# A change to a kernel

A Trainium2 kernel in raw Bass. Each change is traced through the code before it is run; then its result is given, and at the end why.

## The inputs

From the reference program:

~~~python
D_MODEL = 1024
BATCH = 1
SEQ = 1024
DEPTH = 1
DEC_BATCH = 8
DEC_SEQ = 8
PAST_LEN = 4096
PAGE_SIZE = 128
HEAD_DIM = 64
W_A = D_MODEL // 2
W_B = D_MODEL // 4
W_C = D_MODEL // 4
W_MIX = W_A + W_B + W_C
H_A = W_A // HEAD_DIM
KV_A = 2
REP_A = H_A // KV_A
Q_COLS = H_A * HEAD_DIM
KV_COLS = KV_A * HEAD_DIM
L_CMP = 32
SEL_BLOCK = 64
TOP_K = 16
N_LOCAL_FORCED = 2
FORCE_SCORE = 1.0e4
WINDOW = 512
WIN_QBLK = 128
SEL_QBLK = 64
CONV_B = 31
GN_GROUPS = 4
CONV_C = 4
LRU_BLOCKS = 4
LRU_BW = W_C // LRU_BLOCKS
LRU_C = 8.0
NUM_BUCKETS = 32
MAX_DISTANCE = 128
SM_SCALE = HEAD_DIM ** -0.5
EPS = 1e-6
NEG = -1e30
_SIZES = (Q_COLS, KV_COLS, KV_COLS, KV_COLS, KV_COLS, KV_COLS, KV_COLS, 3 * H_A, W_A, 2 * W_B, W_B, W_C, W_C)
D_IN = Q_COLS + 6 * KV_COLS + 3 * H_A + W_A + 3 * W_B + 2 * W_C
kernel_name = 'hymba_nsa_conformer_rglru_step'
~~~

The reference program's inputs, by name, type and shape:

~~~text
x_prompt: float32 [1, 1024, 1024]
x_sample: float32 [8, 8, 1024]
cache_cmp_k: float32 [1, 320, 128, 2, 64]
cache_cmp_v: float32 [1, 320, 128, 2, 64]
cache_sel_k: float32 [1, 320, 128, 2, 64]
cache_sel_v: float32 [1, 320, 128, 2, 64]
cache_win_k: float32 [1, 8, 512, 2, 64]
cache_win_v: float32 [1, 8, 512, 2, 64]
state_conv_b: float32 [1, 8, 30, 256]
state_conv_c: float32 [1, 8, 3, 256]
state_rglru: float32 [1, 8, 256]
page_table: int32 [8, 32]
rel_bias: float32 [32, 8]
g_pre: float32 [1, 1024]
g_post: float32 [1, 1024]
w_in: float32 [1, 1024, 3096]
w_out: float32 [1, 1024, 1024]
w_cmp_k: float32 [1, 32, 64]
w_cmp_v: float32 [1, 32, 64]
conv_b_w: float32 [1, 31, 256]
conv_b_b: float32 [1, 256]
gn_gain: float32 [1, 256]
gn_bias: float32 [1, 256]
w_pw_b: float32 [1, 256, 256]
conv_c_w: float32 [1, 4, 256]
conv_c_b: float32 [1, 256]
w_lru_a: float32 [1, 4, 64, 64]
b_lru_a: float32 [1, 256]
w_lru_x: float32 [1, 4, 64, 64]
b_lru_x: float32 [1, 256]
lru_lambda: float32 [1, 256]
~~~

## The kernel

This version passes the check below. Parts that the changes do not touch are left out, as marked.

~~~python
from contextlib import ExitStack
import numpy as np
import concourse.bass as bass
from concourse import mybir
F32 = mybir.dt.float32
I32 = mybir.dt.int32
ALU = mybir.AluOpType
ACT = mybir.ActivationFunctionType
X = mybir.AxisListType.X
P = 128
D = 1024
T = 1024
NB = 8
DS = 8
S = NB * DS
TOK = T + S
NT = T // P
KD = D // P
HD = 64
G = 2
R = 4
# ... lines 22 to 29 left out
NCB = PAST // L_CMP
# ... lines 31 to 127 left out
def program(nc, dram, outs, scratch):
    with ExitStack() as ctx:
# ... lines 130 to 142 left out
        FREE = at["proj"] + 6 * TOK
# ... lines 144 to 161 left out
        ident = c_("ident")
# ... lines 163 to 179 left out
        late = sb("late", [P, 1536])
# ... lines 181 to 191 left out
        PS = ctx.enter_context(nc.psum_tensor("PS", [P, 8 * 512], F32))
        def bank(b, n=1):
            return PS[:, 512 * b:512 * (b + n)]
# ... lines 195 to 216 left out
        SEM = {}
# ... lines 218 to 242 left out
        def act_strip(act):
            act.wait_ge(startup_evac, 4)
            act.dma_start(scratch["strip"], strip[0:H, :].rearrange("h (o c) -> h o c", o=1).to_broadcast([H, P, SKEW])).then_inc(strip_out, 16)
# ... lines 246 to 273 left out
        def pool_compress(pool):
            pool.wait_ge(rows_ready, 1)
            pool.wait_ge(ld_x[8], 16)
            for n in range(2 * NB):
                src = dram["cmp_k"] if n < NB else dram["cmp_v"]
                if n == NB:
                    pool.wait_ge(k_compressed, 1)
                    pool.dma_start(wcmp, dram["w_cmp_v"].to_broadcast([P, L_CMP * HD])).then_inc(ld_wcmp_v, 16)
# ... lines 282 to 286 left out
        def act_startup(act):
# ... lines 288 to 291 left out
            def loads():
                for u in range(4):
                    act.dma_start(rel[u * BUCKETS:(u + 1) * BUCKETS, 0:H], dram["rel_bias"]).then_inc(ld_rel, 16)
                act.dma_start(rel[:, H:2 * H], dram["rel_bias"][BUCKETS - 1:BUCKETS, :].to_broadcast([P, H])).then_inc(ld_rel, 16)
# ... lines 296 to 300 left out
                act.dma_start(wcmp, dram["w_cmp_k"].to_broadcast([P, L_CMP * HD])).then_inc(ld_wcmp, 16)
                act.dma_start(cwb[:, :], dram["w_small"]).then_inc(ld_wbc, 16)
                act.dma_start(w_gate[:, :, :], dram["w_gate"]).then_inc(ld_wc, 16)
            for n in range(9):
# ... lines 305 to 307 left out
                act.activation(late[0:rows, 0:D], xn[0:rows, n, :], ACT.Square, accum_out=ssq[0:rows, n:n + 1]).then_inc(sq_done, 1)
                act.wait_ge(sq_done, n + 1)
                act.activation(rstd[0:rows, n:n + 1], ssq[0:rows, n:n + 1], ACT.Sqrt, scale=1.0 / D, bias=eps[0:rows, :]).then_inc(rms, 1)
                if n == 4:
                    loads()
        def act_tables(act):
# ... lines 314 to 319 left out
            act.activation(strip[0:H, :], b[0:H, 0:SKEW], ACT.Copy, scale=-1.0).then_inc(startup_evac, 1)
# ... lines 321 to 363 left out
        def act_softplus(act):
# ... lines 365 to 367 left out
            act.activation(spl[:, 2:4], spl[:, 0:2], ACT.Exp, scale=-1.0).then_inc(a_done, 1)
# ... lines 369 to 371 left out
        def act_gates(act, k0, k1):
            for k, (c, t0, n) in enumerate(CC + CC):
                if k0 <= k < k1:
# ... lines 375 to 377 left out
                    bias = p_("b_a" if k < 6 else "b_x", c)
                    act.activation(dst, mail_bank(m)[:, 0:n], ACT.Sigmoid, bias=bias).then_inc(taken[m % 2], 1)
# ... lines 380 to 382 left out
        def act_decay(act, step):
            for c in range(2):
                if step == 0:
                    act.wait_ge(scan_in, c + 1)
                    act.activation(i_gate[c], r_gate(c), ACT.Tanh, scale=spl[:, 10 + c:11 + c]).then_inc(a_done, 1)
                    act.drain()
                    act.activation(r_gate(c), r_gate(c), ACT.Exp, scale=spl[:, 12 + c:13 + c]).then_inc(a_done, 1)
# ... lines 390 to 400 left out
        def act_swish(act):
            for c in range(2):
                act.wait_ge(norm_done, 6 + 3 * (c + 1))
                act.activation(conv[c], conv[c], ACT.Silu, scale=p_("gn_gain", c), bias=p_("gn_bias", c)).then_inc(silu_n, 1)
# ... lines 405 to 448 left out
        def dve_startup(dve):
            def scale(n):
# ... lines 451 to 504 left out
        def dve_xc(dve):
            for s in range(2):
                dve.wait_ge(proj_sb[s], PORDER.index(2) + 1)
# ... lines 508 to 615 left out
        def pe_tables(pe):
# ... lines 617 to 630 left out
            for c in range(2):
                for a in range(2):
                    last = pe.transpose(b[:, 240 * c + 120 * a:240 * c + 120 * (a + 1)],
                                        states[0:120, 256 * a + c * P:256 * a + (c + 1) * P], ident[0:120, 0:120])
# ... lines 635 to 644 left out
        def pe_startup(pe):
            pe.wait_ge(ld_cst, 16)
            def turn(n, h):
                pe.wait_ge(x_scaled, n + 1)
                rows = P if n < NT else S
# ... lines 650 to 652 left out
                for k in range(4):
                    kk = 4 * h + k
                    last = pe.transpose(bank(6 + m % 2)[:, k * P:k * P + rows], xn[0:rows, n, kk * P:(kk + 1) * P], ident[0:rows, 0:rows])
                last.then_inc(x_turned, 1)
            def chunk(s, j, between):
                t0, n = CHUNKS[j]
                for k in range(KD):
# ... lines 660 to 663 left out
                    last = pe.matmul(bank(3 * s + j)[:, 0:n], ring[:, s, k * P:(k + 1) * P], xT[:, k, t0:t0 + n], start=(k == 0), stop=(k == KD - 1))
# ... lines 665 to 677 left out
        def pe_project(pe, n, q0=0, q1=6):
            for q in range(q0, q1):
# ... lines 680 to 684 left out
                for k in range(KD):
                    last = pe.matmul(bank(3 * s + j)[:, 0:w], ring[:, s, k * P:(k + 1) * P],
# ... lines 687 to 689 left out
        def pe_states_c(pe):
            for s in range(2):
                pe.wait_ge(proj_sb[s], PORDER.index(2) + 1)
            b = mail_bank(M_STC)
            bank_free(pe, M_STC)
            for c in range(2):
                x = proj[:, XC + c, :]
                pe.transpose(b[0:3, c * P:(c + 1) * P], x[:, T - 3:T], ident)
                last = pe.transpose(b[0:S, 256 + c * P:256 + (c + 1) * P], x[:, T:], ident)
            post(pe, M_STC, last)
        def pe_states_b(pe):
# ... lines 701 to 703 left out
            for c in range(2):
                pe.transpose(b[0:CB_W - 1, c * P:(c + 1) * P], uu[c][:, T - CB_W + 1:T], ident)
                last = pe.transpose(b[0:S, 256 + c * P:256 + (c + 1) * P], uu[c][:, T:], ident)
            post(pe, M_STB, last)
        def pe_gates(pe, k0, k1):
            if k0 == 0:
                pe.wait_ge(ld_wbc, 16)
                pe.wait_ge(uc_done, 1)
            for k, (c, t0, n) in list(enumerate(CC + CC))[k0:k1]:
# ... lines 713 to 715 left out
        def pe_mean(pe, k0, k1):
            pe.wait_ge(conv_done, 2)
            for k, (c, t0, n) in list(enumerate(CC))[k0:k1]:
# ... lines 719 to 721 left out
        def pe_var(pe, k0, k1):
            for k, (c, t0, n) in list(enumerate(CC))[k0:k1]:
# ... lines 724 to 735 left out
        def pe_last_states(pe):
# ... lines 737 to 739 left out
            for c in range(2):
                last = pe.transpose(mail_bank(m)[0:1 + NB, c * P:(c + 1) * P], i_gate[c][:, T - 1::DS], ident)
            post(pe, m, last)
        def pe_branch_gates(pe):
            pe.wait_ge(ld_wc, 16)
            pe.wait_ge(pads_done, 2)
            for j, (t0, n) in enumerate(CHUNKS):
# ... lines 747 to 753 left out
        def pe_turn_gates(pe):
            bank_free(pe, M_GT)
            pe.wait_ge(gates_sb, 3)
            for n in range(NT + 1):
                w = P if n < NT else S
                last = pe.matmul(mail_bank(M_GT)[0:w, n * 3 * H:(n + 1) * 3 * H], gates_t[:, n * P:n * P + w], c_("fold"), start=True, stop=True)
            post(pe, M_GT, last)
        def carve(a, n):
            return MAIN[:, a:a + n]
        X0 = at["xT"]
        NAT = [VS, VW, KC, VC, KS, KW]
        nat = carve(X0, 6 * 9 * P).rearrange("p (s n c) -> p s n c", s=6, n=9)
        oraw = carve(X0 + 2 * 9 * P, 2 * 4 * 512).rearrange("p (b c n) -> p b c n", b=2, c=4)
        a1 = X0 + 6 * 9 * P
        ptc = carve(a1, NT * G * P).rearrange("p (i g q) -> p i g q", i=NT, g=G)
        prob = carve(a1 + 2048, 4 * 512).rearrange("p (b g n) -> p b g n", b=2, g=G)
        probt = carve(a1 + 4096, 4 * 512).rearrange("p (b g n) -> p b g n", b=2, g=G)
        vb = carve(a1 + 6144, R * P).rearrange("p (r c) -> p r c", r=R)
        oo = carve(a1 + 6656, 2 * R * P).rearrange("p (b n) -> p b n", b=2)
        peaks_p = carve(a1 + 7680, 64).rearrange("p (b u) -> p b u", b=2)
# ... lines 774 to 780 stand in the diff
        vd = carve(X0, 2 * PAST).rearrange("p (b n) -> p b n", b=2)
        selectors = carve(at["proj"] + 2 * TOK, 4 * 3 * P)
        NEW = PAST
        NEW_W = PAST + 3 * DS
        SN = PAST + 4 * DS + WIN
        sd = carve(X0 + 8192, SN)
        a2 = X0 + 8192 + SN
        ptd2 = carve(a2, 2 * 512).rearrange("p (b n) -> p b n", b=2)
        assert a2 + 1024 <= FREE
# ... lines 790 to 792 left out
        kct = late[:, 0:NB * P]
        scd = late[:, NB * P:NB * P + 4 * P].rearrange("p (a n) -> p a n", a=4)
# ... lines 795 to 802 left out
        halves = carve(a1 + 8016, 256)
        pair4 = halves.rearrange("p (a n) -> p a n", a=4)
        kcn_flat = kcn[:, :, :].rearrange("p b c -> p (b c)")
        qbd = kcn_flat[:, 0:NB * Q].rearrange("p (b q) -> p b q", b=NB)
        vnt = kcn_flat[:, NB * Q:NB * Q + NB * 2 * DS]
        mask2 = kcn_flat[:, 640:768]
        osb, osb1 = kcn_flat[:, 768:896], kcn_flat[:, 896:960]
        gd = sb("gd", [P, 4, 3])
        sm = sb("sm", [P, 48])
        sms = [sm[:, :], proj_flat[:, (QT + 3) * TOK:(QT + 3) * TOK + 48]]
# ... lines 813 to 819 stand in the diff
            assert n not in SEM
            SEM[n] = sem(n)
        nat_sb = [sem("nat_act"), sem("nat_dve")]
        kw_ld, vw_ld, dp_sb, dv = [[sem(f"{n}{b}") for b in range(2)] for n in "kw_ld vw_ld dp_sb dv".split()]
        kd_ld, vd_ld = [[sem(f"{n}{b}") for b in range(4)] for n in "kd_ld vd_ld".split()]
        ld_wo = [sem("ld_wo0"), sem("ld_wo1")]
        xo_ld, y_st = [sem(f"xo_ld{b}") for b in range(3)], [sem(f"y_st{b}") for b in range(3)]
        def wait_projections(eng, i=NPROJ // 2):
            for s in range(2):
                eng.wait_ge(proj_sb[s], i)
        def pe_natural(pe):
            wait_projections(pe)
            for n in range(9):
                w = P if n < NT else S
# ... lines 834 to 836 left out
                for s, c in enumerate(NAT):
                    last = pe.transpose(b[0:w, s * P:(s + 1) * P], proj[:, c, n * P:n * P + w], ident)
                last.then_inc(SEM["nat_ps"], 1)
        NAT_DVE = [5, 7]
        def natural(eng, copy, mine):
            for j, n in enumerate(mine):
                w = P if n < NT else S
# ... lines 844 to 846 left out
        def nat_bank(n):
            return bank(2 * (n % 3), 2)
# ... lines 849 to 858 left out
        def sp_natural(sp):
            for k, key in enumerate(("win_k", "win_v")):
                sp.dma_start(outs[11 + 2 * k][0, :, 0:WIN - DS].rearrange("b w g d -> b w (g d)"), dram[key][:, DS:, :]).then_inc(out_done, 16)
            wait_natural(sp)
            for s, o in ((2, 2), (3, 4), (4, 6), (0, 8)):
                sp.dma_start(outs[o][0, 0].rearrange("(n p) g d -> p n (g d)", p=P), nat[:, s, 0:NT, :]).then_inc(SEM["nat_out"], 16)
                sp.dma_start(outs[o + 1][0].rearrange("b t g d -> (b t) (g d)"), nat[0:S, s, 8, :]).then_inc(SEM["nat_out"], 16)
            for s, o in ((5, 10), (1, 12)):
                sp.dma_start(outs[o][0, 0].rearrange("(n p) g d -> p n (g d)", p=P), nat[:, s, NT - WIN // P:NT, :]).then_inc(SEM["nat_out"], 16)
                sp.dma_start(outs[o + 1][0, :, WIN - DS:].rearrange("b t g d -> b t (g d)"), nat[0:S, s, 8, :]).then_inc(SEM["nat_out"], 16)
        def dve_prompt_blocks(dve):
            wait_projections(dve, 8)
            q = proj[:, QT:QT + R, :]
            dve.tensor_scalar(q[:, :, 0:T], q[:, :, 0:T], -HD ** -0.5, None, ALU.mult)
            dve.tensor_scalar(q[:, :, T:], q[:, :, T:], HD ** -0.5, None, ALU.mult)
            dve.memset(kcb, 0.0)
            for k, (c, w) in enumerate(((KC, "wk"), (VC, "wv"))):
                wb = p_(w, 0, L_CMP).rearrange("p (o j) -> p o j", o=1).to_broadcast([P, T // L_CMP, L_CMP])
# ... lines 877 to 880 left out
                dve.tensor_reduce(kcs[:, k, :], prod, X, ALU.add)
            dve.drain()
            for g in range(G):
                dve.tensor_scalar(kcb[g * HD:(g + 1) * HD, g * 32:(g + 1) * 32], kcs[g * HD:(g + 1) * HD, 0, :], -1.0, None, ALU.mult)
            dve.tensor_copy(vc4.rearrange("p (r n) -> p r n", r=R), kcs[:, 1:2, :].to_broadcast([P, R, 32]))
            dve.drain().then_inc(SEM["kc_ready"], 1)
        def pe_prompt_blocks(pe):
            pe.wait_ge(SEM["kc_ready"], 1)
            bank_free(pe, M_VC)
            post(pe, M_VC, pe.transpose(mail_bank(M_VC)[:, 0:P], vc4, ident))
        def pe_prompt_scores(pe, m):
            bank_free(pe, m)
            s = mail_bank(m).rearrange("p (i r n) -> p i r n", i=2, r=R)
            for j in range(2):
                i = 2 * (m - M_PC) + j
                for r in range(R):
# ... lines 897 to 901 left out
        def dve_prompt_scores(dve, m):
            o = sc.rearrange("p (i g r n) -> p i g r n", i=NT, r=R, g=G)
            posted(dve, m)
            for j in range(2):
                i = 2 * (m - M_PC) + j
                s = mail_bank(m)[:, j * 256:(j + 1) * 256].rearrange("p (r g n) -> p g r n", r=R, g=G)
                b = cbias[:, :, 28 - 4 * i:60 - 4 * i].rearrange("p (g r) n -> p g r n", g=G)
                last = dve.tensor_tensor(o[:, i], s, b, ALU.add)
            last.then_inc(taken[m % 2], 1)
        def dve_prompt_cmp(dve):
            dve.wait_ge(taken[(M_PC + 3) % 2], (M_PC + 3) // 2 + 1)
            rows = sc.rearrange("p (h n) -> p h n", n=32)
            spread = lambda x: x.rearrange("p (h o) -> p h o", o=1).to_broadcast([P, 64, 32])
            dve.drain()
            dve.tensor_reduce(mc, rows, X, ALU.max)
# ... lines 917 to 920 left out
        def dve_prompt_norm(dve):
            rows = sc.rearrange("p (h n) -> p h n", n=32)
            spread = lambda x: x.rearrange("p (h o) -> p h o", o=1).to_broadcast([P, 64, 32])
            dve.wait_ge(SEM["cmp_exp"], 1)
            dve.tensor_reduce(lc, rows, X, ALU.add)
# ... lines 926 to 934 left out
        def act_prompt_exp(act):
            act.wait_ge(SEM["cmp_max"], 1)
            act.activation(sc, sc, ACT.Exp).then_inc(SEM["cmp_exp"], 1)
        def pe_prompt_turn(pe):
            pe.wait_ge(SEM["cmp_p"], 1)
            wait_natural(pe)
            for k in range(2 * NT):
                last = pe.transpose(bank(0, 4)[:, k * P:(k + 1) * P], sc[:, k * P:(k + 1) * P], ident)
            last.then_inc(SEM["cmp_pt_ps"], 1)
        def act_prompt_turn(act):
            act.wait_ge(SEM["cmp_pt_ps"], 1)
            flat = ptc.rearrange("p i g q -> p (i g q)")
            for h in range(2):
                act.activation(flat[:, h * T:(h + 1) * T], bank(2 * h, 2), ACT.Copy)
# ... lines 949 to 954 left out
        def pe_decode_keys(pe):
            pe.wait_ge(k_compressed, 1)
            for m in range(M_KT, M_KT + 2):
                bank_free(pe, m)
                for b in range(4):
                    last = pe.transpose(mail_bank(m)[:, b * P:(b + 1) * P], kcn[:, 4 * (m - M_KT) + b, :], ident)
# ... lines 961 to 968 left out
        def dve_decode_queries(dve):
# ... lines 970 to 972 left out
            for g in range(G):
                rows = slice(g * HD, (g + 1) * HD)
                for r in range(R):
                    dve.tensor_copy(qbd[rows].rearrange("p b (g t r) -> p b g t r", g=G, r=R)[:, :, g, :, r],
                                    proj[rows, QT + r, T:].rearrange("p (b t) -> p b t", b=NB))
            dve.drain().then_inc(SEM["qbd_ready"], 1)
        def dve_new_values(dve):
            wait_projections(dve, 10)
            for k, c in enumerate((VS, VW)):
# ... lines 982 to 1001 left out
        def dve_decode_scores(dve):
            posted(dve, M_TG)
            hm = c_("head").rearrange("p (o h) -> p o h", o=1).to_broadcast([P, 12, H])
            dve.tensor_tensor(gtmp[:, :, :], mail_bank(M_TG)[:, 0:96].rearrange("p (a h) -> p a h", h=H), hm, ALU.mult).then_inc(taken[M_TG % 2], 1)
            dve.wait_ge(taken[M_TG % 2], M_TG // 2 + 1)
            dve.tensor_reduce(gd[:, :, :].rearrange("p a b -> p (a b)"), gtmp[:, :, :], X, ALU.add)
            posted(dve, M_DC)
            spread = lambda x: x.rearrange("p (a o) -> p a o", o=1).to_broadcast([P, 4, P])
            bias = dec_bias[:, 0:NCB].rearrange("p (o n) -> p o n", o=1).to_broadcast([P, 4, P])
            dve.tensor_tensor(scd, mail_bank(M_DC).rearrange("p (a n) -> p a n", a=4), bias, ALU.add).then_inc(taken[M_DC % 2], 1)
            dve.wait_ge(taken[M_DC % 2], M_DC // 2 + 1)
            dve.tensor_reduce(sm[:, 0:4], scd, X, ALU.max)
            dve.drain()
            dve.tensor_tensor(scd, scd, spread(sm[:, 0:4]), ALU.subtract).then_inc(SEM["dc_sub"], 1)
        def dve_decode_norm(dve):
            spread = lambda x: x.rearrange("p (a o) -> p a o", o=1).to_broadcast([P, 4, P])
            dve.wait_ge(SEM["dc_exp"], 1)
            dve.tensor_reduce(sm[:, 4:8], scd, X, ALU.add)
# ... lines 1020 to 1028 left out
        def act_decode_exp(act):
            act.wait_ge(SEM["dc_sub"], 1)
            act.activation(scd, scd, ACT.Exp).then_inc(SEM["dc_exp"], 1)
        def pe_importance(pe):
# ... lines 1033 to 1039 left out
            for pr in range(4):
                last = pe.transpose(mail_bank(M_DPT)[:, pr * P:(pr + 1) * P], scd[:, pr, :], ident)
# ... lines 1042 to 1058 left out
        def pe_masks(pe):
# ... lines 1060 to 1065 left out
            for h in range(2):
                m = M_VN + h
                bank_free(pe, m)
                for b in range(4):
                    last = pe.transpose(mail_bank(m)[0:2 * DS, b * P:(b + 1) * P], vnt[:, (4 * h + b) * 2 * DS:(4 * h + b + 1) * 2 * DS], ident)
                post(pe, m, last)
        def act_masks(act):
            posted(act, M_MASK)
            act.activation(halves, mail_bank(M_MASK)[:, 0:4 * NBLK], ACT.Copy).then_inc(taken[M_MASK % 2], 1)
            for h in range(2):
                posted(act, M_VN + h)
# ... lines 1077 to 1090 stand in the diff
                heads = 1 if nk_ == 3 else 4 // nk_
                for r0 in range(0, R, heads):
                    STEPS.append((i, c, br, k0, nk_, kind, r0, heads))
                PARTS.append((i, c, first, len(STEPS)))
            TILE_STEPS[i] = (first_step, len(STEPS))
            TILE_PARTS[i] = len(parts)
# ... lines 1097 to 1102 stand in the diff
        SECOND = set()
        while n < len(PARTS):
            i, c, a, b = PARTS[n]
            if b - a == 1 and n + 1 < len(PARTS) and PARTS[n + 1][3] - PARTS[n + 1][2] == 1:
                BATCH.append([a, a + 1])
                SECOND.add(n + 1)
                n += 2
            else:
                BATCH += [list(range(k, min(k + 2, b))) for k in range(a, b, 2)]
                n += 1
        B_OF = {k: b for b, ks in enumerate(BATCH) for k in ks}
        PART_OF = {k: n for n, p in enumerate(PARTS) for k in range(p[2], p[3])}
        def batch(b):
            return BATCH[b] if 0 <= b < len(BATCH) else []
        ROUND = [("s", k) for k in BATCH[0]]
        for b in range(len(BATCH)):
            ROUND += [("t", k) for k in BATCH[b]] + [("s", k) for k in batch(b + 1)]
        PLACE = {x: n for n, x in enumerate(ROUND)}
        def score_set(k, g):
            return bank(2 * (PLACE["s", k] % 3) + g)
        def turn_set(k, g):
            return bank(2 * (PLACE["t", k] % 3) + g)
        def values_bank(n):
            return bank(7 if n in SECOND else 6)
        def done_batch(i):
            return B_OF[TILE_STEPS[i][1] - 1]
        SLOTS = [(b, j) for b in range(1, len(BATCH) + 1) for j in range(len(BATCH[b - 1]))
                 if not any(PART_OF[k] in SECOND for k in BATCH[b - 1])]
        TAIL = len(BATCH) + 1
        SLOTS += [(TAIL, j) for j in range(2 * R)]
        SIDE, at_slot = [], 0
        for i in ORDER:
            for c in [None] + [PARTS[n][1] for n in range(FIRST_PART[i], LAST_PART[i] + 1)]:
                while SLOTS[at_slot][0] < done_batch(i) + (c is not None):
                    at_slot += 1
                SIDE.append((SLOTS[at_slot], i, "cmp" if c is None else "weight", c))
                at_slot += 1
        LAST_SIDE = {i: max(m for m, x in enumerate(SIDE) if x[1] == i) for i in ORDER}
        def dve_pairs_prepare(dve):
# ... lines 1142 to 1146 left out
            for r in range(R):
                dve.tensor_copy(vb[32 * r:32 * r + 32, r, :], vct[32 * r:32 * r + 32, :])
            dve.drain().then_inc(SEM["vb_ready"], 1)
        def act_pairs(act):
            def evac(k):
                for g in range(G):
                    n = width(k)
                    act.wait_ge(SEM["t_ps"], 2 * k + g + 1)
                    if k >= 2:
                        act.wait_ge(SEM["pv_ps"], k - 1)
# ... lines 1157 to 1168 stand in the diff
                act.activation(gap, gap, ACT.Exp).then_inc(SEM["stat_exp"], 1)
            for b, ks in enumerate(BATCH):
                for k in ks:
                    exp(k)
                for i in range(NT - 1, 3, -1):
                    if done_batch(i) == b:
                        join(i)
                for k in ks:
                    evac(k)
        def dve_pairs(dve):
            def peak(k):
                i, c, br, k0, nk_, kind, r0, heads = STEPS[k]
                n = width(k)
                dve.wait_ge(SEM["s_ps"], k + 1)
# ... lines 1183 to 1189 stand in the diff
                            v = s.rearrange("p (a n) -> p a n", a=2)
                            dve.tensor_tensor_reduce(v, v, diag[:, 0:h + 1:h, :], 1.0, BIG, ALU.add, ALU.min, m).then_inc(SEM["s_max"], 1)
                        else:
                            dve.tensor_tensor(s[:, n - 2 * P:], s[:, n - 2 * P:], diag[:, h, :], ALU.add)
                            dve.drain()
                            dve.tensor_reduce(m, s, X, ALU.min).then_inc(SEM["s_max"], 1)
                    else:
                        v = s.rearrange("p (h n) -> p h n", h=heads)
                        if kind == "near":
                            dve.tensor_tensor(v, v, diag[:, h:h + heads, 2 * P - nk_ * P:], ALU.add)
                            dve.drain()
                        if kind == "edge":
# ... lines 1202 to 1217 stand in the diff
            def gaps(i):
                pk, gp, w, top = views(i)
                dve.tensor_tensor(top, pk[:, :, 0, :], pk[:, :, 1, :], ALU.min)
                dve.drain()
                for f in range(2):
# ... lines 1223 to 1234 stand in the diff
                    dve.tensor_tensor(top, w[:, :, 0, :], w[:, :, 1, :], ALU.add)
                    dve.drain()
                    dve.reciprocal(lsum, lsum)
                    dve.drain()
                    dve.tensor_tensor(by_head, by_head, gate, ALU.mult)
                    dve.drain()
                    for f in range(2):
                        last = dve.tensor_tensor(w[:, :, f, :], gp[:, :, f, :], top, ALU.mult)
# ... lines 1243 to 1284 stand in the diff
            for m, (at_, i, kind, c) in enumerate(SIDE):
                if kind == "weight":
# ... lines 1287 to 1298 stand in the diff
                pe.wait_ge(SEM["side_sb"], m)
            behind = [n for n in SECOND if B_OF[PARTS[n][2]] + 1 < at_[0]]
            if behind:
                pe.wait_ge(SEM["o_sb2"], max(behind) + 1)
            if kind == "cmp":
                for r in range(R):
                    for g in range(G):
                        last = pe.matmul(bank(7)[g * HD:(g + 1) * HD, r * P:(r + 1) * P], vb[:, r, g * HD:(g + 1) * HD], ptc[:, i, g, :], start=True, stop=True)
            else:
                pe.wait_ge(SEM["w_ready"], ORDER.index(i) + 1)
# ... lines 1309 to 1315 stand in the diff
            for h in range(2):
                pe.wait_ge(taken[(M_VN + h) % 2], (M_VN + h) // 2 + 1)
            pe.wait_ge(SEM["vb_ready"], 1)
            def place_free(kind, k):
                n = PLACE[kind, k] - 3
                if n >= 0:
                    before, m = ROUND[n]
                    pe.wait_ge(SEM["p_sb"] if before == "s" else SEM["t_sb"], 2 * m + 2)
            def scores(k):
                i, c, br, k0, nk_, kind, r0, heads = STEPS[k]
                place_free("s", k)
                for h in range(heads):
                    for g in range(G):
                        rows = slice(g * HD, (g + 1) * HD)
                        last = pe.matmul(score_set(k, g)[:, h * nk_ * P:(h + 1) * nk_ * P], proj[rows, QT + r0 + h, i * P:(i + 1) * P],
                                         proj[rows, (KS, KW)[br], k0 * P:(k0 + nk_) * P], start=True, stop=True)
                last.then_inc(SEM["s_ps"], 1)
            def turn(k):
                for g in range(G):
                    pe.wait_ge(SEM["p_sb"], 2 * k + g + 1)
                    if g == 0:
                        place_free("t", k)
                    for e in range(width(k) // P):
                        last = pe.transpose(turn_set(k, g)[:, e * P:(e + 1) * P], prob[:, k % 2, g, e * P:(e + 1) * P], ident)
                    last.then_inc(SEM["t_ps"], 1)
            def values(k):
                i, c, br, k0, nk_, kind, r0, heads = STEPS[k]
                n = PART_OF[k]
# ... lines 1344 to 1349 stand in the diff
                for g in range(G):
                    pe.wait_ge(SEM["t_sb"], 2 * k + g + 1)
                for e in range(nk_):
                    for g in range(G):
                        p = probt[:, k % 2, g, 0:width(k)].rearrange("p (h e q) -> p h e q", h=heads, e=nk_)[:, :, e, :]
                        o = values_bank(n)[g * HD:(g + 1) * HD, r0 * P:(r0 + heads) * P].rearrange("p (h q) -> p h q", h=heads)
                        last = pe.matmul(o, nat[:, br, k0 + e, g * HD:(g + 1) * HD], p, start=(e == 0), stop=(e == nk_ - 1))
                last.then_inc(SEM["pv_ps"], 1)
            for k in BATCH[0]:
                scores(k)
            for b in range(TAIL + 1):
                for j, k in enumerate(batch(b - 1)):
                    values(k)
                    for m, item in enumerate(SIDE):
                        if item[0] == (b, j):
                            pe_side(pe, m)
                for k in batch(b):
                    turn(k)
                if b == len(BATCH) - 1:
                    pe_decode_keys_turn(pe, 0, 0)
                for k in batch(b + 1):
                    scores(k)
        TAIL_SIDES = [m for m, item in enumerate(SIDE) if item[0][0] == TAIL]
        NC = PAST // 512
        ROUNDS = 5
        QUARTERS = [(b2, g, 32 * (2 * b2 + g)) for b2 in range(2) for g in range(G)]
# ... lines 1376 to 1384 left out
        def keys_bank(b2):
            return bank(KEYS + b2)
        def turned_bank(c):
            return bank(TURNED + c % 2)
        def scores_bank(r, c):
            return bank(SCORED + k_no(r, c) % 2)
        def gather(p):
            o = bank(6 + p % 2)
            return o[:, 0:HD], o[:, HD:2 * HD], o[:, 2 * HD:3 * HD], o[:, 3 * HD:3 * HD + P], o[:, 3 * HD + P:3 * HD + P + 2 * DS]
# ... lines 1394 to 1402 left out
        def pool_values(pool, pr, h):
            for b2 in range(2):
                pool.indirect_dma_start(vd[:, b2, h * 2048:(h + 1) * 2048], None, half_rows("sel_v"),
                                        bass.IndirectOffsetOnAxis(row8[:, 2 * pr + b2, h:h + 1], 0)).then_inc(vd_ld[2 * h + b2], 16)
        def pool_first_keys(pool):
            pool.wait_ge(taken[M_MASK % 2], M_MASK // 2 + 1)
            pool.wait_ge(SEM["cmp_pt_ps"], 1)
            pool.wait_ge(so_out, 16 * N_SO)
            pool.wait_ge(k_compressed, 2)
            for h in range(2):
                pool_keys(pool, 0, h)
# ... lines 1414 to 1421 stand in the diff
                        pool.wait_ge(SEM["kused"], 2 * rnd + h + 1)
# ... lines 1423 to 1429 stand in the diff
                    sp.dma_start(dst[:, b2, :], dram[src][2 * pr + b2].rearrange("(p j) c -> p (j c)", p=P)).then_inc(ld[b2], 16)
            sp.wait_ge(SEM["s_max"], 2 * NS)
            window(0, "win_k", kw_d, kw_ld)
            window(0, "win_v", vw_d, vw_ld)
            for rnd in range(4):
                if rnd < 3:
                    sp.wait_ge(SEM["wkused"], rnd + 1)
                    window(rnd + 1, "win_k", kw_d, kw_ld)
                if rnd == 3:
# ... lines 1439 to 1442 left out
                if rnd >= 1:
                    sp.wait_ge(SEM["wvused"], rnd)
                    window(rnd, "win_v", vw_d, vw_ld)
# ... lines 1446 to 1453 left out
        def act_decode(act):
            def keys(r, c):
# ... lines 1456 to 1458 left out
                act.activation(ktc[:, k_no(r, c) % 2].rearrange("p b n -> p (b n)"), bank(KEYS, 2), ACT.Copy).then_inc(SEM["kt_sb"], 1)
            def exp(p, n):
# ... lines 1461 to 1466 left out
                act.activation(sd[:, a:b], sd[:, a:b], ACT.Exp, bias=sm[:, 40:41] if n < 5 else sm[:, 41:42],
                               accum_out=sm[:, 28 + n:29 + n] if n < 5 else sm[:, 43:44]).then_inc(SEM["ex_d"], 1)
            keys(0, 0)
            for rnd in range(ROUNDS):
                r, p = rnd, rnd - 1
                for c in range(NC + 1):
                    if p >= 0 and c in EXP_SLOT:
                        exp(p, EXP_SLOT[c])
                    if p == 0 and c == 0:
                        act.wait_ge(SEM["oz"], NT)
# ... lines 1477 to 1482 left out
        def dve_decode(dve):
# ... lines 1484 to 1486 left out
            def mask(r):
                dve.tensor_copy(mask2.rearrange("p (n k) -> p n k", k=2),
                                halves[:, r * NBLK:(r + 1) * NBLK].rearrange("p (n o) -> p n o", o=1).to_broadcast([P, NBLK, 2]))
                dve.drain()
            def peak(r, c):
                peaks = sms[r % 2][:, 16:16 + NC + 3]
                dve.wait_ge(SEM["sd_ps"], k_no(r, c) + 1)
                if r >= 1:
                    dve.wait_ge(SEM["dp_ps"], p_no(r - 1, c) + 1)
                s = scores_bank(r, c)
                if c < NC:
                    v = s.rearrange("p (j k) -> p j k", j=4)
                    e = v[:, :, P - NEAR:]
                    dve.tensor_tensor(e, e, near[:, 4 * c:4 * c + 4, :], ALU.add)
                    dve.drain()
                    m = mask2.rearrange("p (o k) -> p o k", o=1).to_broadcast([P, 4, P])
                    dve.tensor_tensor_reduce(sd[:, c * 512:(c + 1) * 512].rearrange("p (j k) -> p j k", j=4), v, m, 1.0, NEG,
                                             ALU.add, ALU.max, peaks[:, c:c + 1]).then_inc(SEM["sd_used"], 1)
                else:
                    dve.tensor_tensor_reduce(sd[:, NEW_W + DS:], s, win, 1.0, NEG, ALU.add, ALU.max, peaks[:, NC + 2:NC + 3]).then_inc(SEM["sd_used"], 1)
                    dve.drain()
                    dve.tensor_reduce(sms[r % 2][:, 41:42], peaks[:, NC + 1:], X, ALU.max, negate=True).then_inc(SEM["mx_win"], 1)
            def new_tokens(r):
# ... lines 1510 to 1514 left out
                dve.tensor_tensor(two, gather(r)[4].rearrange("p (k t) -> p k t", k=2),
                                  new.rearrange("p (o t) -> p o t", o=1).to_broadcast([P, 2, DS]), ALU.add)
                dve.drain()
                dve.tensor_reduce(peaks[:, NC:NC + 2], two, X, ALU.max)
                dve.drain()
                dve.tensor_reduce(sms[r % 2][:, 40:41], peaks[:, 0:NC + 1], X, ALU.max, negate=True).then_inc(SEM["mx_sel"], 1)
            def finish(p):
# ... lines 1522 to 1524 left out
                dve.tensor_reduce(sm[:, 42:43], sm[:, 28:33], X, ALU.add)
# ... lines 1526 to 1535 left out
                dve.tensor_tensor(osb.rearrange("p (k d) -> p k d", k=2), osb1.rearrange("p (o d) -> p o d", o=1).to_broadcast([P, 2, HD]),
                                  blocks.rearrange("p (o d) -> p o d", o=1).to_broadcast([P, 2, HD]), ALU.add).then_inc(SEM["o_sb"], 1)
            def gate(p):
                dve.wait_ge(SEM["ot_ps"], p + 1)
                for g in range(G):
                    rows = slice(g * HD, (g + 1) * HD)
                    o = gather(p)[3][rows].rearrange("p (b g t r) -> p g r b t", b=2, g=G, r=R)[:, g]
                    z = proj[rows, ZA:ZA + R, p * 2 * DS + T:(p + 1) * 2 * DS + T].rearrange("p r (b t) -> p r b t", b=2)
# ... lines 1544 to 1546 left out
            for rnd in range(ROUNDS):
                r, p = rnd, rnd - 1
                if r < 4:
                    mask(r)
                for c in range(NC + 1):
                    if p == 0 and c == 1:
                        dve.wait_ge(SEM["oz"], NT)
# ... lines 1554 to 1562 left out
                    if c == 3 and p >= 1:
                        gate(p - 1)
                    if r < 4:
                        peak(r, c)
            finish(3)
            gate(3)
# ... lines 1569 to 1583 left out
        def pe_decode(pe):
            def scores(r, c):
                if c == NC - 1:
                    if r == 0:
                        pe.wait_ge(SEM["side_sb"], len(SIDE))
                        pe.wait_ge(SEM["o_sb2"], len(PARTS))
# ... lines 1590 to 1643 left out
            def result(p):
                pe.wait_ge(SEM["o_sb"], p + 1)
                pe.transpose(gather(p)[3], osb, ident).then_inc(SEM["ot_ps"], 1)
# ... lines 1647 to 1694 left out
        def sp_output(sp):
            sp.wait_ge(SEM["oz"], NT)
            sp.dma_start(gpost, dram["g_post"].to_broadcast([P, D])).then_inc(SEM["ld_gp"], 16)
# ... lines 1698 to 1701 left out
            for h in range(2):
                sp.dma_start(gpost_s[S * h:S * (h + 1), :], dram["g_post"][:, h * 512:(h + 1) * 512].to_broadcast([S, 512])).then_inc(SEM["ld_gp"], 16)
# ... lines 1704 to 1748 left out
        def act_output(act):
            act.wait_ge(SEM["vused"], 8)
            for m, n in enumerate(OUT):
                for h in range(HALVES[m]):
# ... lines 1753 to 1755 left out
                    act.activation(junk, out_bank(m, h), ACT.Square, accum_out=sq).then_inc(SEM["y_sq"], 1)
                act.wait_ge(SEM["y_ms"], m + 1)
                act.activation(rstd[:, m:m + 1], rstd[:, m:m + 1], ACT.Sqrt).then_inc(SEM["y_rt"], 1)
        def dve_output(dve):
            dve.wait_ge(SEM["ld_gp"], 48)
            for m, n in enumerate(OUT):
# ... lines 1762 to 1767 left out
                if n == NT:
                    gain(0)
                    dve.wait_ge(SEM["y_fold"], 1)
                    dve.tensor_scalar(root, bank(TURNED)[:, 0:1], 1.0 / D, EPS, ALU.mult, ALU.add).then_inc(SEM["y_ms"], 1)
# ... lines 1772 to 2053 left out
~~~

## The check

Each version is built for the chip and then run in the instruction-level simulator with its race detector on. The run must end, and the outputs must be finite and agree with the reference within bounds. A version can fail by a data race, a semaphore race, a deadlock, NaN or inf, wrong values, a read of memory that it has not written, or a refusal by the build. The simulator fills memory that was never written with NaN and refuses most reads of bytes that still belong to an earlier tile.

## Change 1, to the kernel above

~~~diff
--- before.py
+++ after.py
@@ -774,7 +774,10 @@
         sums = carve(a1 + 7744, 64).rearrange("p (b u) -> p b u", b=2)
         gap, lsum, wgt = carve(a1 + 7808, 32), carve(a1 + 7840, 16), carve(a1 + 7856, 32)
         vct = carve(a1 + 7888, P)
-        assert a1 + 8272 <= FREE
+        wgt_s, peaks_s, sums_s = [carve(a1 + 8272 + 16 * n, 16) for n in range(3)]
+        oraw_s = late[:, 0:2 * 512].rearrange("p (c n) -> p c n", c=2)
+        oo_s = late[:, 2 * 512:3 * 512]
+        assert a1 + 8320 <= FREE
         sc = carve(at["proj"], 2048)
         kd = carve(0, 2 * PAST).rearrange("p (b n) -> p b n", b=2)
         wo = carve(0, KD * D).rearrange("p (k n) -> p k n", k=KD)
@@ -813,7 +816,7 @@
         topk = kcn_flat[:, 896:968]
         names = """bc_done nat_ps nat_out kc_ready vb_ready cmp_max cmp_exp cmp_p cmp_pt_ps cmp_pt kct_sb
             qbd_ready dc_sub dc_exp dc_pair dc_p ld_sel topk_done vnt_ready za_silu
-            s_ps s_max p_sb t_ps t_sb pv_ps side_ps side_sb o_sb2 stat_gap stat_exp w_ready mixing oz
+            s_ps s_max p_sb t_ps t_sb pv_ps side_ps side_sb o_sb2 stat_gap stat_exp w_ready row_sum mixing oz
             kt_ps kt_sb dpair kused vused wkused wvused sd_ps sn_ps sd_used mx_sel mx_win ex_d dp_ps o_d o_sb ot_ps
             ld_gp y_ps y_sq y_ms y_rt y_gain y_fold y_out""".split()
         for n in names:
@@ -1077,14 +1080,27 @@
                 act.activation(vn[0:2 * DS, h * 512:(h + 1) * 512], mail_bank(M_VN + h)[0:2 * DS, :], ACT.Copy).then_inc(taken[(M_VN + h) % 2], 1)
         BIG = 3e38
         STEPS, TILE_STEPS, TILE_PARTS, PARTS = [], {}, {}, []
-        ORDER = list(range(NT - 1, -1, -1))
+        ORDER = [7, 0, 6, 1, 5, 2, 4, 3]
+        def before(i):
+            same = [n for n, x in enumerate(ORDER) if n < ORDER.index(i) and ((x < 4 and i < 4) or (x >= 4 and i >= 4 and x % 2 == i % 2))]
+            return max(same, default=-1) + 1
+        def raw(i, c):
+            return oraw_s[:, c, :] if i < 4 else oraw[:, i % 2, c, :]
+        def mixed(i):
+            return oo_s if i < 4 else oo[:, i % 2, :]
+        def peaks_of(i):
+            return peaks_s if i < 4 else peaks_p[:, i % 2, :]
+        def sums_of(i):
+            return sums_s if i < 4 else sums[:, i % 2, :]
+        def weights_of(i):
+            return wgt_s if i < 4 else wgt
         for i in ORDER:
             first_step = len(STEPS)
             if i < 4:
                 parts = [(0, 0, i + 1, "near"), (1, 0, i + 1, "near")]
             else:
                 parts = [(0, 0, i - 3, "far"), (0, i - 3, 4, "near"), (1, i - 4, 1, "edge"), (1, i - 3, 4, "near")]
-            order = [0, 1, 3, 2] if i in (5, 7) else [2, 0, 1, 3] if i == 6 else [2, 1, 3, 0] if i == 4 else [0, 1]
+            order = [0, 1] if i < 4 else [0, 1, 3, 2] if i % 2 else [2, 0, 1, 3]
             for c in order:
                 br, k0, nk_, kind = parts[c]
                 first = len(STEPS)
@@ -1097,6 +1113,7 @@
         NS = len(STEPS)
         FIRST_PART = {i: next(n for n, p in enumerate(PARTS) if p[0] == i) for i in ORDER}
         LAST_PART = {i: max(n for n, p in enumerate(PARTS) if p[0] == i) for i in ORDER}
+        SUMMED = [k for k in range(NS) if STEPS[k][7] == R]
         def width(k):
             return STEPS[k][4] * STEPS[k][7] * P
         BATCH, n = [], 0
@@ -1157,12 +1174,17 @@
                     act.activation(probt[:, k % 2, g, 0:n], turn_set(k, g)[:, 0:n], ACT.Copy).then_inc(SEM["t_sb"], 1)
             def exp(k):
                 i, c, br, k0, nk_, kind, r0, heads = STEPS[k]
+                if k - 2 in SUMMED:
+                    act.wait_ge(SEM["row_sum"], SUMMED.index(k - 2) + 1)
                 for g in range(G):
                     act.wait_ge(SEM["s_max"], 2 * k + g + 1)
                     for h in range(heads):
                         u = c * 8 + (r0 + h) * 2 + g
+                        if heads == R:
+                            last = act.activation(prob[:, k % 2, g, h * P:(h + 1) * P], score_set(k, g)[:, h * P:(h + 1) * P], ACT.Exp, scale=-1.0, bias=peaks_of(i)[:, u:u + 1])
+                            continue
                         last = act.activation(prob[:, k % 2, g, h * nk_ * P:(h + 1) * nk_ * P], score_set(k, g)[:, h * nk_ * P:(h + 1) * nk_ * P],
-                                              ACT.Exp, scale=-1.0, bias=peaks_p[:, i % 2, u:u + 1], accum_out=sums[:, i % 2, u:u + 1])
+                                              ACT.Exp, scale=-1.0, bias=peaks_of(i)[:, u:u + 1], accum_out=sums_of(i)[:, u:u + 1])
                     last.then_inc(SEM["p_sb"], 1)
             def join(i):
                 act.wait_ge(SEM["stat_gap"], 8 - i)
@@ -1183,7 +1205,7 @@
                 for g in range(G):
                     s = score_set(k, g)[:, 0:n]
                     u0 = c * 8 + r0 * 2 + g
-                    m = peaks_p[:, i % 2, u0:u0 + 2 * heads - 1:2]
+                    m = peaks_of(i)[:, u0:u0 + 2 * heads - 1:2]
                     h = 1 + g * R + r0
                     if heads == 1 and kind == "near":
                         if n == 512:
@@ -1202,16 +1224,24 @@
                             dve.tensor_tensor(v, v, c_("winmask").rearrange("p (o n) -> p o n", o=1).to_broadcast([P, heads, P]), ALU.add)
                             dve.drain()
                         dve.tensor_reduce(m, v, X, ALU.min).then_inc(SEM["s_max"], 1)
+            def row_sums(k):
+                i, c, br, k0, nk_, kind, r0, heads = STEPS[k]
+                dve.wait_ge(SEM["p_sb"], 2 * k + 2)
+                for g in range(G):
+                    u = c * 8 + g
+                    last = dve.tensor_reduce(sums_of(i)[:, u:u + 2 * R - 1:2], prob[:, k % 2, g, :].rearrange("p (h n) -> p h n", h=R), X, ALU.add)
+                last.then_inc(SEM["row_sum"], 1)
+                dve.drain()
             def part_out(n):
                 i, c, first, end = PARTS[n]
                 dve.wait_ge(SEM["pv_ps"], end)
                 if n == 0:
                     dve.wait_ge(SEM["nat_out"], 16 * N_NAT)
-                if n == FIRST_PART[i] and i < NT - 2:
-                    dve.wait_ge(SEM["oz"], ORDER.index(i) - 1)
-                dve.tensor_copy(oraw[:, i % 2, c, :], values_bank(n)).then_inc(SEM["o_sb2"], 1)
+                if n == FIRST_PART[i] and before(i) > 0:
+                    dve.wait_ge(SEM["oz"], before(i))
+                dve.tensor_copy(raw(i, c), values_bank(n)).then_inc(SEM["o_sb2"], 1)
             def views(i):
-                pk = peaks_p[:, i % 2, :].rearrange("p (b f u) -> p b f u", b=2, u=8)
+                pk = peaks_of(i).rearrange("p (b f u) -> p b f u", b=2, u=8)
                 gp = gap.rearrange("p (b f u) -> p b f u", b=2, u=8)
                 w = wgt.rearrange("p (b f u) -> p b f u", b=2, u=8)
                 return pk, gp, w, lsum.rearrange("p (b u) -> p b u", b=2)
@@ -1223,12 +1253,12 @@
                     last = dve.tensor_tensor(gp[:, :, f, :], top, pk[:, :, f, :], ALU.subtract)
                 last.then_inc(SEM["stat_gap"], 1)
             def weights(i):
-                pk, gp, w, top = views(i)
-                l = sums[:, i % 2, 0:8 * TILE_PARTS[i]]
+                l = sums_of(i)[:, 0:8 * TILE_PARTS[i]]
                 gate = gate_n[:, i, H:3 * H].rearrange("p (b g r) -> p b r g", b=2, g=G)
                 by_head = lsum.rearrange("p (b r g) -> p b r g", b=2, g=G)
                 dve.wait_ge(SEM["p_sb"], 2 * TILE_STEPS[i][1])
                 if i >= 4:
+                    pk, gp, w, top = views(i)
                     dve.wait_ge(SEM["stat_exp"], 8 - i)
                     dve.tensor_tensor(wgt, gap, l, ALU.mult)
                     dve.drain()
@@ -1243,42 +1273,49 @@
                 else:
                     dve.reciprocal(lsum, l)
                     dve.drain()
-                    last = dve.tensor_tensor(wgt[:, 0:16].rearrange("p (b r g) -> p b r g", b=2, g=G), by_head, gate, ALU.mult)
+                    last = dve.tensor_tensor(wgt_s.rearrange("p (b r g) -> p b r g", b=2, g=G), by_head, gate, ALU.mult)
                 last.then_inc(SEM["w_ready"], 1)
             def side(m):
                 at_, i, kind, c = SIDE[m]
                 dve.wait_ge(SEM["side_ps"], m + 1)
                 if kind == "cmp":
-                    if i < NT - 2:
-                        dve.wait_ge(SEM["oz"], ORDER.index(i) - 1)
-                    dve.tensor_copy(oo[:, i % 2, :], bank(7)).then_inc(SEM["side_sb"], 1)
+                    if before(i) > 0:
+                        dve.wait_ge(SEM["oz"], before(i))
+                    dve.tensor_copy(mixed(i), bank(7)).then_inc(SEM["side_sb"], 1)
                 else:
-                    o = oraw[:, i % 2, c, :]
+                    o = raw(i, c)
                     dve.tensor_tensor(o, o, bank(7), ALU.mult).then_inc(SEM["side_sb"], 1)
             dve.wait_ge(strip_in, 16)
             wait_natural(dve)
-            for k in BATCH[0]:
-                peak(k)
+            peak(BATCH[0][0])
             for b in range(TAIL + 1):
-                for j, k in enumerate(batch(b - 1)):
-                    if k + 1 == PARTS[PART_OF[k]][3]:
-                        part_out(PART_OF[k])
-                        dve.drain()
-                    for m, item in enumerate(SIDE):
-                        if item[0] == (b, j):
-                            side(m)
+                for j in range(2):
+                    if j < len(batch(b - 1)):
+                        k = batch(b - 1)[j]
+                        if k + 1 == PARTS[PART_OF[k]][3]:
+                            part_out(PART_OF[k])
+                            dve.drain()
+                        for m, item in enumerate(SIDE):
+                            if item[0] == (b, j):
+                                side(m)
+                    if j == 0:
+                        for k in batch(b)[1:]:
+                            peak(k)
+                        for i in ORDER:
+                            if i >= 4 and done_batch(i) == b:
+                                dve.drain()
+                                gaps(i)
                 for m, item in enumerate(SIDE):
                     if item[0][0] == b == TAIL:
                         side(m)
+                for k in batch(b):
+                    if k in SUMMED:
+                        row_sums(k)
                 for i in ORDER:
                     if done_batch(i) == b:
                         weights(i)
-                for k in batch(b + 1):
+                for k in batch(b + 1)[:1]:
                     peak(k)
-                for i in ORDER:
-                    if i >= 4 and done_batch(i) - 1 == b:
-                        dve.drain()
-                        gaps(i)
         def pool_pairs(pool):
             pool.wait_ge(SEM["za_silu"], 2)
             added = 0
@@ -1287,12 +1324,12 @@
                     pool.wait_ge(SEM["side_sb"], m + 1)
                     if added:
                         pool.wait_ge(SEM["mixing"], added)
-                    pool.tensor_tensor(oo[:, i % 2, :], oo[:, i % 2, :], oraw[:, i % 2, c, :], ALU.add).then_inc(SEM["mixing"], 1)
+                    pool.tensor_tensor(mixed(i), mixed(i), raw(i, c), ALU.add).then_inc(SEM["mixing"], 1)
                     added += 1
                     if m == LAST_SIDE[i]:
                         pool.wait_ge(SEM["mixing"], added)
                         z = proj[:, ZA:ZA + R, i * P:(i + 1) * P]
-                        pool.tensor_tensor(z, oo[:, i % 2, :].rearrange("p (r q) -> p r q", r=R), z, ALU.mult).then_inc(SEM["oz"], 1)
+                        pool.tensor_tensor(z, mixed(i).rearrange("p (r q) -> p r q", r=R), z, ALU.mult).then_inc(SEM["oz"], 1)
         def pe_side(pe, m):
             at_, i, kind, c = SIDE[m]
             if m > 0:
@@ -1309,7 +1346,7 @@
                 for r in range(R):
                     for g in range(G):
                         u = c * 8 + 2 * r + g
-                        last = pe.matmul(bank(7)[g * HD:(g + 1) * HD, r * P:(r + 1) * P], wgt[:, u:u + 1].to_broadcast([P, HD]), ident, start=True, stop=True)
+                        last = pe.matmul(bank(7)[g * HD:(g + 1) * HD, r * P:(r + 1) * P], weights_of(i)[:, u:u + 1].to_broadcast([P, HD]), ident, start=True, stop=True)
             last.then_inc(SEM["side_ps"], 1)
         def pe_pairs(pe):
             pe.wait_ge(SEM["cmp_pt"], 1)
@@ -1344,6 +1381,8 @@
                 if k == PARTS[n][2]:
                     if n in SECOND:
                         pe.wait_ge(SEM["side_sb"], sum(x[0][0] <= B_OF[k] for x in SIDE))
+                        free = max((m for m in SECOND if m < n), default=-1)
+                        pe.wait_ge(SEM["o_sb2"], free + 1) if free >= 0 else None
                     else:
                         free = max((m for m in range(n) if m not in SECOND), default=-1)
                         pe.wait_ge(SEM["o_sb2"], free + 1) if free >= 0 else None
@@ -1414,8 +1453,6 @@
         def pool_decode(pool):
             pool.wait_ge(SEM["oz"], NT)
             pool.wait_ge(SEM["nat_out"], 16 * N_NAT)
-            for h in range(2):
-                pool_values(pool, 0, h)
             for rnd in range(4):
                 for h in range(2):
                     if rnd < 3:
@@ -1423,7 +1460,7 @@
                         pool_keys(pool, rnd + 1, h)
                     if rnd >= 1:
                         pool.wait_ge(SEM["vused"], 2 * (rnd - 1) + h + 1)
-                        pool_values(pool, rnd, h)
+                    pool_values(pool, rnd, h)
         def sp_decode(sp):
             def window(pr, src, dst, ld):
                 for b2 in range(2):
~~~

### Trace

1. Hunks in order.
 - Carves: `wgt_s`, `peaks_s`, `sums_s` at a1+8272 to a1+8320; `oraw_s` and `oo_s` on `late`; new assert.
 - New semaphore `row_sum`.
 - `ORDER = [7, 0, 6, 1, 5, 2, 4, 3]`, with helpers `before`, `raw`, `mixed`, `peaks_of`, `sums_of`, `weights_of`, and new part orders.
 - `SUMMED`: steps with four heads.
 - ACT `exp`: waits on `row_sum`; no `accum_out` for four heads.
 - DVE: `row_sums`; `part_out`, `views`, `weights`, `side` redirected; peaks and `gaps` reordered.
 - Pool and PE sides use the helpers; `values` gains an `o_sb2` wait for bank 7.
 - `pool_decode`: round 0 values move behind the round 1 keys.

2. Space. a1 = X0+6912, so the top is X0+15232. `FREE` is at["proj"]+6*1088 = at["proj"]+6528. If proj follows the 8*1088 = 8704 columns of xT, `FREE` = X0+15232, so the assert holds with equality. The layout dictionary is left out, but no other figure contradicts this. `halves` ends at a1+8272, so the new 48 columns do not touch it.

3. Steps. Tile 7: k 0-12 (edge is 12). Tile 0: 13, 14. Tile 6: 15-27 (edge 15). Tile 1: 28-31. Tile 5: 32-42 (edge 42). Tile 2: 43-50. Tile 4: 51-60 (51 edge, 52 far). Tile 3: 61-68. `NS` = 69, `SUMMED` = [12, 13, 14, 15, 42, 51, 52]. Batches: 0 = [0,1], 6 = [12,13], 7 = [14,15], 21 = [42], 26 = [51,52], 34 = [67,68]. `SECOND` = {4, 6, 19}. Done batches in ORDER: 6, 7, 13, 15, 21, 25, 30, 34.

4. Sides. Slots b = 7, 8, 27 are excluded.
 - Tile 7: (6,0), then (9,0) to (10,1).
 - Tile 0: (11,0), (11,1), (12,0).
 - Tile 6: (13,0), (14,0) to (15,1).
 - Tile 1: (16,0), (16,1), (17,0).
 - Tile 5: (21,0), (22,0), (23,0), (23,1), (24,0).
 - Tile 2: (25,0), (26,0), (26,1).
 - Tile 4: (30,0), (31,0) to (32,1).
 - Tile 3: (34,0), (35,0), (35,1).

 No side falls in the tail, so `TAIL_SIDES` is empty. Its users are left out.

5. Is bank 7 overwritten between adjacent second parts 4 and 6? values(13) waits `side_sb` >= 1, the one side before it. values(15) needs no further side, but the new wait is `o_sb2` >= 5, after part_out(4) at b=7. Side (9,0) has `behind` = {4, 6} and waits `o_sb2` >= 7. values(52) waits for all sides with b <= 26 and for `o_sb2` >= 7; side (30,0) waits `o_sb2` >= 20. The bank always has one owner.

6. Can `row_sums` race with the next exp in `prob[k % 2]`? exp(14) waits `row_sum` >= 1 and exp(15) waits 2; exp(16) and exp(17) wait 3 and 4; exp(44) waits 5; exp(53) and exp(54) wait 6 and 7. Each is raised in the preceding DVE batch, after `p_sb` >= 2k+2. Four heads with nk 1 fill all 512 columns that the reduce reads. The output slice u:u+7:2 has four elements, as the reduce needs.

7. Does `weights` see fresh sums? The Trainium skill's page on VectorE says that DVE's own pipeline flush does not make a same-engine read-after-write safe. `row_sums` ends in `dve.drain()` before `weights`, and ACT's accumulated sums are covered by `p_sb` 2*TILE_STEPS[i][1]. Step 12 is summed at b=6, just before weights(7); step 42 at b=21 before weights(5).

8. Deadlock through the split peaks? DVE b=0 does peak(0) before the loop, peak(1) at j=0, then peak(2). At b=7 DVE does part_out(3), peak(15), part_out(4), the row sums of 14 and 15, weights(0), peak(16). part_out(3) needs values(12), which PE issues ahead of turn(14), and its `t_sb` comes from ACT's batch 6. scores(16) needs p_sb of 15, raised after peak(15) and `row_sum` 2 (b=6). In the single batch 21, peak(42) comes at the end of b=20 and `batch(21)[1:]` is empty. At b=34 peak(68) precedes the turn. At any b, side (b,0) on PE precedes the turns, so DVE waiting on it before peak(k1) closes no cycle. `s_max` still rises in step order.

9. gaps(i) and join(i). At b=6 DVE has peaked 12 and 13 and drains, then raises `stat_gap` to 1; ACT's join(7) waits exactly that, and weights(7) waits `stat_exp` 1 later in the same b. Large tiles come as 7, 6, 5, 4, so 8-i counts 1 to 4. `lsum` is used by gaps and then weights of the same tile, with no small tile's weights between.

10. Reuse of `wgt_s`: written at b = 7, 15, 25, 34. PE reads at up to 12, 17, 26, 35, and DVE's `side` waits `side_ps` for each, so all reads precede the next write. `wgt`: written at 6, 13, 21, 30; reads end at 10, 15, 24, 32. peaks and sums buffers are shared only by tiles with another tile between; the later peak follows the earlier weights in DVE order, and ACT's exp follows `s_max`.

11. Reuse of raw and mixed. `before` gives 7:0, 0:0, 6:0, 1:2, 5:1, 2:4, 4:3, 3:6. Tile 1's first part_out is at b=15 and needs oz 2, whose sides end at (12,0). Tile 3's is at b=33 and needs oz 6, whose sides end at (26,1). All are satisfiable, and the Pool is then done with the shared buffer.

12. Is `late` free? `kct` covers columns 0-1023 and `scd` 1024-1535. `kct` feeds the M_DC scores, which DVE waited for; `scd` is read by PE transposes issued before `pe_pairs`. The page on TensorE says matmuls complete in program order, so part_out(4), waiting on `pv_ps`, follows those reads. The ACT exp of `scd` precedes `dc_exp`, which DVE waited for. Where `vn` and the decode windows lie is left out; if `vn` sat on `late`, tile 0's raw output would spoil it. No printed line puts them there. The SP window loads wait `s_max` 2*NS.

13. Are `raw` reads and writes visible? Part_out(11) and side (16,1) both fall at b=16, j=1, with a drain between. Tile 3's part_out(23) and side (35,1) do likewise. The Pool waits `side_sb` m+1 before reading, and its `z` product waits `mixing`.

14. `pool_decode`. Round 0: `kused` >= 1, keys(1,0), values(0,0), `kused` >= 2, keys(1,1), values(0,1). Values of pair 0 are consumed in round 1 (p = rnd-1) and `kused` 1 and 2 come from round 0 key transposes, so no cycle shows. The removed early block held no wait; both `oz` and `nat_out` waits stay above the loop. For rounds 1 to 3 the `vused` wait still stands before each values gather.

15. Forecast: no fault follows from the printed lines. The riskiest access is the write of `oraw_s` over `late`, closed for its known tenants by `dve.wait_ge(SEM["pv_ps"], end)` behind PE order; next is bank 7 for part 6, closed by the new `o_sb2` wait. The residue is unseen tenants of `late` and unseen users of the empty tail list. A pass is expected.

Verdict before the run: it passes the check (chance of passing: 77 in 100).

### Result

The version passed the check. It also gave the right result on a Trainium2 chip.

## Why change 1 passed

A near version failed with a data race:

~~~text
PsumBankConflict: PSUM bank conflict (core 0): PE WRITE(PS) and the earlier DVE READ(PS) both use PSUM bank 7, partitions 0-31, and nothing orders them: the earlier instruction is DVE instruction #611 and engine PE is only synchronized with DVE instructions through #610.
Prior Instruction I-3051 : DVE TensorCopy wait:S[pv_ps]>=14 out=[dt.float32@late_set:[[1536, 128], [1, 512]]] in=[dt.float32@PS_set+3584:[[4096, 128], [1, 512]]]  update:S[o_sb2]++1
[cut]
~~~

From that version to this one:

~~~diff
--- before.py
+++ after.py
@@ -1382,4 +1382,6 @@
                     if n in SECOND:
                         pe.wait_ge(SEM["side_sb"], sum(x[0][0] <= B_OF[k] for x in SIDE))
+                        free = max((m for m in SECOND if m < n), default=-1)
+                        pe.wait_ge(SEM["o_sb2"], free + 1) if free >= 0 else None
                     else:
                         free = max((m for m in range(n) if m not in SECOND), default=-1)
~~~

The easiest place to break was PSUM bank 7. The new `ORDER` places two paired batches side by side: batch 6 is [12, 13] and batch 7 is [14, 15]. Parts 4 and 6 are therefore both in `SECOND`, and `values_bank` sends both to bank 7.

Before its first matmul, values(15) waits for `side_sb` >= 1. values(13) already needed that count, so it says nothing about part 4. The non-`SECOND` part between them, part 5, waits only for `o_sb2` >= 4. The waits on `t_sb` reach DVE only through `peak(15)`, which DVE issues before part_out(4).

The line that keeps it right is `free = max((m for m in SECOND if m < n), default=-1)` with its `o_sb2` wait. For n = 6 it gives free = 4 and a wait for `o_sb2` >= 5, which is the increment of the very copy that reads bank 7.

The near version lacks only these two lines. Its message names that copy: `pv_ps` >= 14 is the end of part 4, the input offset 3584 is bank 7, and the output is `late_set`. The PE instruction is not printed; it is likely the first matmul of values(15). DVE #610 is likely the last reduce of `peak(15)`.

The rule is in the message and agrees with the Trainium skill's PSUM page: two engines on one bank and quadrant must be ordered.

The trace in hindsight. The forecast was right, and step 5 decided it: it asked about adjacent second parts 4 and 6 and closed the question with `o_sb2` >= 5. Step 15 ranked the write over `late` above it, while the near version's run shows bank 7 as the real hazard.

Step 2 rested on the unprinted layout of `proj` after `xT`. Step 12 rested on the unprinted place of `vn` and on an unprinted call order, and steps 4 and 15 left the users of the empty `TAIL_SIDES` open. The build and the simulator pass settle that the assert holds and that these unseen lines cause no detected fault. The correct chip result is separate evidence for the run made there.

To carry over. When a reordering of work makes two users of one PSUM bank adjacent, count whether the second user's waits include the increment of the first user's evacuating copy. A count that the first user already needed, or a wait met by an instruction issued before that copy, does not order them.
